# A change to a kernel

A Trainium2 kernel in raw Bass. Each change is traced through the code before it is run; then its result is given, and at the end why.

## The inputs

From the reference program:

~~~python
D_MODEL = 1024
BATCH = 1
SEQ = 256
DEPTH = 2
CHUNK = 64
Q_BLOCK = 128
HEAD_DIM = 64
N_HEADS_TOTAL = D_MODEL // HEAD_DIM
N_HEADS_B = N_HEADS_TOTAL // 4
N_HEADS_A = (N_HEADS_TOTAL - N_HEADS_B) // 2
N_HEADS_C = N_HEADS_TOTAL - N_HEADS_A - N_HEADS_B
DIFF_QK_DIM = HEAD_DIM // 2
DIFF_V_DIM = HEAD_DIM
WIDTH_A = N_HEADS_A * HEAD_DIM
WIDTH_B = N_HEADS_B * DIFF_V_DIM
WIDTH_C = N_HEADS_C * HEAD_DIM
B_QK_WIDTH = N_HEADS_B * 2 * DIFF_QK_DIM
D_MIX = WIDTH_A + WIDTH_B + WIDTH_C
IN_COLS = 3 * WIDTH_A + 2 * B_QK_WIDTH + WIDTH_B + 3 * WIDTH_C
LEFT_CHUNKS = 8
BAND = (LEFT_CHUNKS + 1) * CHUNK
REL_CLIP = 128
D_FF = 2816
NORM_EPS = 1e-6
NEG_INF = -1e30
FFN_RESIDUAL_WEIGHT = 0.5
MEM_LEN = 256
NSA_HEADS = 8
NSA_GROUPS = 2
NSA_HEAD_DIM = 64
CMP_BLOCK = 32
CMP_STRIDE = 16
CMP_HIDDEN = 4 * NSA_HEAD_DIM
SEL_BLOCK = 64
N_SEL = 16
WINDOW = 512
NSA_QBLOCK = 64
FORCE_SCORE = 1e4
GLA_HEADS = 4
GLA_HEAD_DK = 64
GLA_HEAD_DV = 128
GLA_RANK = 16
GLA_TAU = 16.0
def setup_inputs(seed=0):
    out = dict(first_inputs(seed))
    for name, value in second_inputs(seed + 1).items():
        if name != "x":
            out[name + "_2"] = value
    return out
def setup_inputs(seed=0):
    import zlib
    import numpy as np
    out = dict(_drawn_inputs(seed))
    spreads = {}
    factors = {'diff_lambda_q1': 3.687,
     'diff_lambda_k1': 8.0,
     'mem_2': 2.956,
     'ln_mix_2': 8.0,
     'b_merge_2': 8.0,
     'nsa_q_norm_2': 8.0,
     'nsa_k_norm_2': 8.0,
     'cmp_pe_2': 30.772,
     'gla_b_gate_2': 8.0,
     'gla_norm_2': 8.0,
     'mem_norm_2': 8.0,
     'mem_w_kv_2': 2.824,
     'mem_q_norm_2': 8.0,
     'mem_k_norm_2': 8.0,
     'ln_mlp_2': 5.934}
    for name, (base, spread) in spreads.items():
        noise = np.random.default_rng([zlib.crc32(name.encode()), seed]).standard_normal(out[name].shape)
        drawn = base * np.exp(spread * noise) if base else spread * noise
        out[name] = jnp.asarray(drawn.astype(out[name].dtype))
    for name, factor in factors.items():
        out[name] = (out[name] * factor).astype(out[name].dtype)
    return out
~~~

## The kernel

This version passes the check below. Parts that the changes do not touch are left out, as marked.

~~~python
import math
from collections import Counter
from contextlib import ExitStack
from dataclasses import dataclass
from typing import Any
import numpy as np
import concourse.bass as bass
from concourse import mybir
F32 = mybir.dt.float32
F32R = mybir.dt.float32r
I32 = mybir.dt.int32
ALU = mybir.AluOpType
ACT = mybir.ActivationFunctionType
AX = mybir.AxisListType
P = 128
S = 256
MT = S // P
D = 1024
KD = D // P
L = 2
EPS = 1e-6
BIG = 1e30
HUGE = 3e38
PIECE = 1024
RING = 7
RING_HI = 5
AHEAD = 4
D_FF = 2816
FFN_STRIPS = D_FF // 256
NA, NB = 6, 4
COLS1 = 3072
QKV_A, QKV_B, QKV_C = 768 + 1152, 0, 768
OUT_ORDER = (3, 4, 5, 6, 7, 0, 1, 2)
FFN_PIECES = FFN_STRIPS * 6
PIECES1 = 2 * FFN_PIECES + COLS1 // 512 * 4 + KD
MLP_STRIPS = 4096 // 512
N_CMP = 15
PIECES2 = 2 * 4 + 13 * 4 + 12 + KD + MLP_STRIPS * 8
PIECES = L * (PIECES1 + PIECES2)
LEVELS = (128, 64, 32, 16, 8, 4, 2, 1)
SCORE, TURNED, OUT = (4, 5), 6, 7
SEG = ((0, P), (P, S))
BLOCKS = (0, P, 2 * P)
HEAD_COL = {"stick": QKV_C, "band": QKV_A}
NSA_UNITS = 17
# ... lines 46 to 49 left out
    def between(n=1):
        for _ in range(n):
            if work:
                order.append(work.pop(0))
# ... lines 54 to 82 left out
BRANCHES = (2, 0, 1)
# ... lines 84 to 133 left out
def mix2_pieces():
    steps = [step for step in mix2_order() if step[0] in ("strip", "rows")]
    return {step: i for i, step in enumerate(steps)}
# ... lines 137 to 158 left out
def f32(a):
    return a.bitcast(F32)
def flat(a):
    return a.rearrange("p a b -> p (a b)")
def tiles(a):
    return a.rearrange("p (m c) -> p m c", m=MT)
SEMAPHORES = (
# ... lines 166 to 186 left out
def memory(nc, T, stack):
    def sb(name, shape, dtype=F32):
        return stack.enter_context(nc.sbuf_tensor(name, list(shape), dtype))
    with nc.sbuf_tensor("raw", [P, RING, PIECE], F32) as raw:
        pass
    lo = sb("lo", [P, RING, PIECE], F32R)
    return Memory(
# ... lines 194 to 202 left out
        soft=sb("soft", [P, 2, 2, 512]),
# ... lines 204 to 209 left out
        psum=stack.enter_context(nc.psum_tensor("psum", [P, 8, 512], F32)),
    )
class Views:
    def __init__(self, M):
        big, special, extra, consts, small = M.big, M.special, M.extra, M.consts, M.small
        at = [0]
        def cell(n):
            at[0] += n
            assert at[0] <= 500, at
            return small[:, at[0] - n:at[0]]
# ... lines 220 to 233 left out
        self.work_post = tiles(big[:, 4096:6144])
        self.x_cells = (cell(2), cell(2), cell(2))
        self.scale = self.x_cells[2]
        self.f_cells = (cell(2), cell(2), cell(2), cell(2))
        self.eps = cell(1)
        self.inv_freq = cell(8)
        self.pre1 = special[:, 3328:3376].rearrange("p (l i k) -> p l i k", l=L, i=3)
        self.pre2 = special[:, 5600:5648].rearrange("p (l i k) -> p l i k", l=L, i=3)
        self.pos_i = small[:, 500:503].bitcast(I32)
        self.pos_f = small[:, 504:507]
        self.trig_flat = extra[:, 1872:1920]
        self.trig = self.trig_flat.rearrange("p (f m i) -> p f m i", f=2, m=3)
        self.hid = [extra[:, 512 + 128 * i:640 + 128 * i] for i in range(3)]
        self.stat = [[cell(8) for _ in range(3)] for _ in range(2)]
        self.z1 = tiles(big[:, 0:6144])
        self.post = [big[:, 6144 + 1024 * i:7168 + 1024 * i] for i in range(3)]
        self.band = big[:, 9216:10752].rearrange("p (h k) -> p h k", h=NA)
        self.alibi = special[:, 0:1024].rearrange("p (h k) -> p h k", h=NB)
        self.lam_in = special[:, 1056:1184].rearrange("p (i k) -> p i k", i=4)
        self.lam_c = special[:, 1184:1186]
        self.subln = special[:, 1216:1280]
        self.lam_t = special[:, 1280:1312]
        self.ob = special[:, 1536:2048]
        self.ob2 = special[:, 2048:2560]
        self.lb = [special[:, 2560 + 384 * i:2944 + 384 * i] for i in range(2)]
        self.lams = cell(8)
        self.c_ratio = [cell(2), cell(2)]
        self.r0 = cell(8)
        self.ob_cells = (cell(8), cell(8), cell(8))
        self.masks_flat = special[:, 0:1024]
        self.masks = self.masks_flat.rearrange("p (i q) -> p i q", i=8)
        self.b_merge = special[:, 1024:4096]
        self.gain12 = special[:, 4096:4864]
        self.gla_gain = special[:, 4864:4865]
        self.w2 = special[:, 4992:5248].rearrange("p (k e d) -> p k e d", k=2, e=2)
        self.w_gate = special[0:16, 5248:5504]
        self.pe_rows = special[:, 5504:5536].rearrange("p (k j) -> p k j", k=2)
        self.b_gate = special[:, 5560:5562]
        self.mem_gain = special[:, 5568:5570]
        self.cmp_gain = special[0:32, 5824:5888]
        self.znq = tiles(big[:, 0:2048])
        self.zz = tiles(big[:, 2048:2640])
        self.gqk = tiles(big[:, 2640:3664])
        self.gv = tiles(big[:, 3664:4688])
        self.gr = tiles(big[:, 4688:5712])
# ... lines 279 to 295 left out
        self.q_buf = M.memkv[:, :, :].rearrange("p m c -> p (m c)").rearrange("p (l t) -> p l t", l=8)
        self.softf = M.soft[:, :, :, :].rearrange("p a b c -> p (a b c)")
        self.mem_sq, self.head_sq = [flat(M.qT), flat(M.kT)], tiles(self.softf[:, 1024:2048])
        self.vb = extra[:, 0:512]
# ... lines 300 to 304 left out
        self.pct = extra[:, 1568:1824]
        self.gates = extra[:, 1824:1872].rearrange("p (m c) -> p m c", m=MT)
        self.glow = self.pct[0:16, :]
        self.kcn = extra[0:32, 1920:1984]
        self.tmp32 = extra[0:32, 1984:2048]
        self.tmp_v = self.hid[1][:, 0:64]
        self.mn16, self.sum16, self.inv16 = cell(16), cell(16), cell(16)
        self.cells24 = (cell(24), cell(24), cell(24))
        self.cells8 = (cell(8), cell(8), cell(8))
        self.m_cells = (cell(2), cell(2), cell(2))
        self.k_cells = (cell(8), cell(8), cell(8))
        self.c_cells = (cell(1), cell(1), cell(1))
# ... lines 317 to 337 left out
    def piece():
        c = n["piece"]
        n["piece"] += 1
        slot, slot_hi = c % RING, c % RING_HI
        if c >= RING:
            sp.wait_ge(sem["used"], c - RING + 1)
        sp.dma_start(M.raw[:, slot, :], T["stream"][c]).then_inc(landed[slot], 16)
    def load(target, source, name="par"):
        for _ in range(3):
            piece()
        sp.dma_start(target, source).then_inc(sem[name], 16)
    def first_mixer(layer):
        if layer:
            sp.wait_ge(sem["x"], 12 * layer)
        for i in range(3):
            load(V.post[i], T["post1"][layer, i].partition_broadcast(P))
        load(M.special[:, 0:1024], T["special1"])
        load(V.lam_in, T["lams"][layer].partition_broadcast(P))
        load(V.lam_c, T["lam_const"][layer].partition_broadcast(P))
        load(V.subln, T["subln"][layer].partition_broadcast(P))
        load(V.band, T["band"][layer])
# ... lines 359 to 415 left out
def in_mixer(c):
    block, at = divmod(c, PIECES1) if c < L * PIECES1 else divmod(c - L * PIECES1, PIECES2)
    if c < L * PIECES1:
        return FFN_PIECES + 6 <= at < PIECES1 - FFN_PIECES - 4
    return 8 <= at < PIECES2 - 8 * MLP_STRIPS - 4
def pool_program(M, sem):
    pool = M.nc.gpsimd
    for c in range(PIECES):
        slot, slot_hi = c % RING, c % RING_HI
        pool.wait_ge(sem["hi"], c + 1)
        parts = 4 if in_mixer(c) else 1
        for i in range(parts):
            w = slice(i * PIECE // parts, (i + 1) * PIECE // parts)
            t = pool.tensor_tensor(M.lo[:, slot, w], M.raw[:, slot, w], f32(M.hi[:, slot_hi, w]), ALU.subtract)
        t.then_inc(sem["lo"], 1)
def pe_program(M, V, sem):
    pe, psum, hi, lo = M.nc.tensor, M.psum, M.hi, M.lo
    h_hi, h_lo, y_hi, y_lo, soft, qT, kT = M.h_hi, M.h_lo, M.y_hi, M.y_lo, M.soft, M.qT, M.kT
    n = Counter()
    free = {0: None, 1: None, "turned": None, "out": None}
    def nxt(name, k=1):
        n[name] += k
        return n[name]
    def wait_free(bank):
        if free[bank]:
            pe.wait_ge(sem[free[bank][0]], free[bank][1])
    def product(out, lhs_hi, lhs_lo, rhs_hi, rhs_lo, start, stop):
        pe.matmul(out, lhs_hi, rhs_hi, start=start, stop=False)
        pe.matmul(out, lhs_hi, rhs_lo, start=False, stop=False)
        return pe.matmul(out, lhs_lo, rhs_hi, start=False, stop=stop)
    def strip_piece(c, j, a_hi, a_lo, bank, feats=None):
        pe.wait_ge(sem["lo"], c + 1)
        slot, slot_hi = c % RING, c % RING_HI
        if feats is not None:
            pe.wait_ge(sem["xlo"], 8 * feats + 4 + j + 1)
        for i in range(2):
            k = 2 * j + i
            for m in range(MT):
                w = slice(i * 512, i * 512 + 512)
                t = product(psum[:, bank + m, :], a_hi[:, k, m * P:m * P + P], a_lo[:, k, m * P:m * P + P],
                            hi[:, slot_hi, w], lo[:, slot, w], k == 0, k == KD - 1)
        t.then_inc(sem["used"], 1)
    def rows_tile(c, m, kt, a_hi, a_lo, bank, start, stop):
        slot, slot_hi = c % RING, c % RING_HI
        for i in range(2):
            w = slice(i * 512, i * 512 + 512)
            t = product(psum[:, bank + 2 * m + i, :], a_hi[:, kt, m * P:m * P + P], a_lo[:, kt, m * P:m * P + P],
                        hi[:, slot_hi, w], lo[:, slot, w], start, stop)
        return t
    def rows(c, kt, a_hi, a_lo, bank, start, stop=False):
        pe.wait_ge(sem["lo"], c + 1)
        for m in range(MT):
            t = rows_tile(c, m, kt, a_hi, a_lo, bank, start, stop)
        t.then_inc(sem["used"], 1)
    def half_rows(c, m, kt, a_hi, a_lo, bank, stop):
        if m == 0:
            pe.wait_ge(sem["lo"], c + 1)
        t = rows_tile(c, m, kt, a_hi, a_lo, bank, False, stop)
        if m:
            t.then_inc(sem["used"], 1)
        elif stop:
            t.then_inc(sem["f"], 1)
    def last_rows(c, kts, a_hi, a_lo, bank, turn, ylo={}):
        for m in range(MT):
            for i, kt in enumerate(kts):
                if m and i == len(kts) - 1 and turn:
                    turn()
                if m == 0 and i in ylo:
                    pe.wait_ge(sem["ylo"], ylo[i])
                half_rows(c + i, m, kt, a_hi, a_lo, bank, i == len(kts) - 1)
# ... lines 486 to 498 left out
    def enter(src, banks, ready, until, c, tile_piece, pair_of):
        f = n["feats"]
        for m in range(MT):
            for j in range(4):
                pe.wait_ge(sem["lo"], c + j + 1)
                pe.wait_ge(sem["xlo"], 8 * f + 4 * m + pair_of(j) + 1)
                t = tile_piece(c + j, m, j)
                if m:
                    t.then_inc(sem["used"], 1)
                elif j > 1:
                    turned_tile(src, 1, range(2 * j - 4, 2 * j - 2), banks, ready, until)
        n["feats"] += 1
    def strip_tile(c, m, j):
        slot, slot_hi = c % RING, c % RING_HI
        for i in range(2):
            k, w = 2 * j + i, slice(i * 512, i * 512 + 512)
            t = product(psum[:, m, :], h_hi[:, k, m * P:m * P + P], h_lo[:, k, m * P:m * P + P],
                        hi[:, slot_hi, w], lo[:, slot, w], k == 0, k == KD - 1)
        return t
    def turn_x(banks):
        stage = n["stage"]
        turned_tile(M.x, 0, range(4), banks, "x" if stage else "x_in", 4 * (stage - 1))
    def enter_stage(c, banks):
        stage = n["stage"]
        n["stage"] += 1
        enter(M.x, banks, "x" if stage else "x_in", 4 * (stage - 1), c, strip_tile, lambda j: j)
# ... lines 525 to 541 left out
        def project(c, s):
            second = s == n0 + 1
            if not second:
                pe.wait_ge(sem["prod"], s - (s == n0 + 2))
            for j in range(4):
                strip_piece(c + j, j, h_hi, h_lo, 2 if second else 0)
        def turn(s):
            bank = 4 if s == n0 else 2
            pe.wait_ge(sem["prod"], s + 1)
            if s > n0 + 1:
                pe.wait_ge(sem["ylo"], s)
            for i in range(kts):
                for m in range(MT):
                    t = pe.transpose(psum[:, bank + i // 2, (i % 2) * S + m * P:(i % 2) * S + m * P + P],
                                     V.work_prod[:, m, i * P:i * P + P], V.ident)
            t.then_inc(sem["turned"], 1)
        def down(c, s):
            pe.wait_ge(sem["ylo"], s + 1)
            for i in range(kts):
                rows(c + i, (s - n0) % 2 * kts + i, y_hi, y_lo, 4, s == n0 and i == 0)
# ... lines 562 to 578 left out
    def turn_qk(kind):
        for i, (src, col, count, _, _) in enumerate(V.qk_jobs(kind, M)):
            slot = i % 2
            wait_free(slot)
            for k in range(count):
                for m in range(MT):
                    t = pe.transpose(psum[:, SCORE[slot], k * S + m * P:k * S + m * P + P],
                                     src[:, m, col + k * P:col + k * P + P], V.ident)
            t.then_inc(sem["qkt"], 1)
            free[slot] = ("qk", nxt("qk"))
    def turn_blocks(slot, cols):
        pe.wait_ge(sem["prob"], nxt("prob"))
        wait_free("turned")
        for i, col in enumerate(cols):
            t = pe.transpose(psum[:, TURNED, i * P:i * P + P], soft[:, slot, 0, col:col + P], V.ident)
        t.then_inc(sem["pturn"], 1)
        free["turned"] = ("pt", nxt("taken"))
    def causal_outs(first, v, col, start):
        for i in range(2):
            pe.wait_ge(sem["pt"], nxt("pt"))
        for block, toks in ((0, slice(0, P)), (1, slice(P, S)), (2, slice(P, S))):
            for g in range(2):
                t = pe.matmul(psum[64 * g:64 * g + 64, OUT, col + toks.start:col + toks.stop], v[g][:, block // 2, :],
                              soft[:, (first + g) % 2, 1, block * P:block * P + P], start=start and block < 2,
                              stop=block != 1, skip_group_check=True)
                if block == 2:
                    t.then_inc(sem["o"], 1)
    def pair_of_scores(first, blocks):
        wait_free(first)
        wait_free(1 - first)
        for i, (cols, weights, moving) in enumerate(blocks):
            for g in range(2):
                half = slice(64 * g, 64 * g + 64)
                t = pe.matmul(psum[:, SCORE[(first + g) % 2], cols], weights[half], moving[half], start=True, stop=True)
                if i == len(blocks) - 1:
                    t.then_inc(sem["score"], 1)
    def causal_scores(first, q, k, ready):
        pe.wait_ge(sem["qk"], ready)
        pair_of_scores(first, ((slice(0, P), q[:, 0:P], k[:, 0:P]), (slice(P, P + S), q[:, P:S], k)))
        for g in range(2):
            free[(first + g) % 2] = ("mn", nxt("mn", 2))
    def mix1(layer, c0, turn_next):
        turned_qk = {}
        def diff_score(u):
            h, m, slot = u // 2, u % 2, u % 2
            keys = (m + 1) * P
            pe.wait_ge(sem["qk"], turned_qk["diff"])
            wait_free(0)
            for j in range(2):
                r = slice(32 * (2 * (h % 2) + j), 32 * (2 * (h % 2) + j) + 32)
                t = pe.matmul(psum[:, SCORE[j], 0:keys], qT[r, h // 2, m * P:m * P + P],
                              kT[r, h // 2, 0:keys], start=True, stop=True)
            t.then_inc(sem["score"], 1)
            free[0] = free[1] = ("mn", nxt("mn", 2))
        def diff_out(u):
            h, m, slot = u // 2, u % 2, u % 2
            pe.wait_ge(sem["pt"], nxt("pt"))
            if u == 0:
                pe.wait_ge(sem["z1"], layer + 1)
                wait_free("out")
            for i in range(m + 1):
                t = pe.matmul(psum[:, OUT, (4 * m + h) * 64:(4 * m + h) * 64 + 64], soft[:, slot, 1, i * P:i * P + P],
                              V.z1[:, i, QKV_B + 512 + 64 * h:QKV_B + 576 + 64 * h], start=i == 0, stop=i == m,
                              skip_group_check=True)
            t.then_inc(sem["o"], 1)
        def stick_scores(u):
            q, k = qT[:, u // 2, :], kT[:, u // 2, :]
            pe.wait_ge(sem["qk"], turned_qk["stick"])
            pair_of_scores(0, ((slice(0, S), k[:, 0:P], q), (slice(S, 384), k[:, P:S], q[:, P:S])))
            for slot in range(2):
                free[slot] = ("lsub", nxt("lsub"))
        def stick_turn(u):
            a = soft[:, u % 2, 0, 0:384]
            pe.wait_ge(sem["prob"], nxt("prob"))
            wait_free("turned")
            pe.matmul(psum[:, TURNED, 0:384], V.tri, a, start=True, stop=False, skip_group_check=True)
            pe.matmul(psum[:, TURNED, P:S], V.ones, a[:, S:384], start=False, stop=True,
                      skip_group_check=True).then_inc(sem["pturn"], 1)
            free["turned"] = ("logw", nxt("logw"))
            nxt("taken")
        def head_outs(kind, u):
            wait_free("out")
            at = HEAD_COL[kind] + 768 + 64 * u
            causal_outs(0, [V.z1[:, :, at + 64 * g:at + 64 * g + 64] for g in range(2)], S * (u // 2 % 2), True)
            free["out"] = ("y1lo", nxt("y1lo"))
        for step in mix1_order():
            what = step[0]
# ... lines 666 to 729 left out
        def evicted(i):
            before = i - 2
            if before < 0:
                return
            name = names[before]
            if name == "merge":
                pe.wait_ge(sem["z_merge"], 6 * layer + before - names.index("merge") + 1)
            else:
                pe.wait_ge(sem["z_" + name], layer + 1)
        def mem_score(u):
            slot = u % 2
            pe.wait_ge(sem["qk"], ready_qk["mem"])
            wait_free(slot)
            for m in range(MT):
                for k in range(2):
                    t = pe.matmul(psum[:, SCORE[slot], m * S + k * P:m * S + k * P + P], qT[:, u, m * P:m * P + P],
                                  kT[:, u, k * P:k * P + P], start=True, stop=True)
            t.then_inc(sem["score"], 1)
            free[slot] = ("mn", nxt("mn", 2))
        def mem_out(u):
            slot = u % 2
            pe.wait_ge(sem["pt"], nxt("pt"))
            if u == 0:
                pe.wait_ge(sem["z_mv"], layer + 1)
            wait_free("out")
            for k in range(2):
                t = pe.matmul(psum[:, OUT, 0:S], M.memkv[:, k, 512 + P * u:640 + P * u],
                              soft[:, slot, 1, k * S:k * S + S], start=k == 0, stop=k == 1)
            t.then_inc(sem["o"], 1)
            free["out"] = ("y2lo", nxt("y2lo"))
# ... lines 760 to 882 left out
        def nsa_turn(u):
            if u == 0:
                pe.wait_ge(sem["cprob"], layer + 1)
                wait_free("turned")
                for m in range(MT):
                    t = pe.transpose(psum[:, TURNED, m * P:m * P + P], V.pc[:, m * P:m * P + P], V.ident)
                t.then_inc(sem["cturn"], 1)
                free["turned"] = ("cpt", layer + 1)
                return
            turn_blocks(u % 2, BLOCKS)
        def nsa_outs(u):
            j, b = (u - 1) // 4, (u - 1) // 2 % 2
            col = S * (j % 2)
            wait_free("out")
            if b == 0:
                pe.wait_ge(sem["cpt"], layer + 1)
                pe.matmul(psum[:, OUT, col:col + S], V.vb[:, j * P:j * P + P], V.pct, start=True, stop=False,
                          skip_group_check=True)
            causal_outs(1, [V.zz[:, :, b * P + 64 * g:b * P + 64 * g + 64] for g in range(2)], col, False)
            if b:
                free["out"] = ("y2lo", nxt("y2lo"))
# ... lines 904 to 1029 left out
def act_program(M, V, sem, landed):
    act, psum, T = M.nc.scalar, M.psum, M.T
    y_hi, soft = M.y_hi, M.soft
    n = Counter()
    pturn = {0: None, 1: None}
    def nxt(name, k=1):
        n[name] += k
        return n[name]
    def own(instruction):
        instruction.then_inc(sem["act"], 1)
        act.wait_ge(sem["act"], nxt("act"))
    def load(target, source, name="par", **how):
        act.dma_start(target, source, **how).then_inc(sem[name], 16)
    def exp_and_ln():
        act.preload_act_table_set("natural_log_exp_and_others")
    def round_piece(c):
        if c >= PIECES or c < n["rounded"]:
            return
        n["rounded"] = c + 1
        slot, slot_hi = c % RING, c % RING_HI
        act.wait_ge(landed[slot], 16 * (c // RING + 1))
        if c >= RING_HI:
            act.wait_ge(sem["used"], c - RING_HI + 1)
        act.activation(M.hi[:, slot_hi, :], M.raw[:, slot, :], ACT.Copy).then_inc(sem["hi"], 1)
    def rsqrt(cells):
        v, t, y = cells
        act.wait_ge(sem["var"], nxt("var"))
        own(act.activation(t, v, ACT.Ln))
        act.activation(y, t, ACT.Exp, scale=-0.5).then_inc(sem["guess"], 1)
        return nxt("rstd")
    def feature_tile(gain, out_hi, banks, m):
        toks = slice(m * P, m * P + P)
        for pair, bank in enumerate(banks):
            act.wait_ge(sem["xt"], 8 * n["feats"] + 4 * m + pair + 1)
            for i in range(2):
                k = 2 * pair + i
                t = act.activation(out_hi[:, k, toks], psum[:, bank, i * P:i * P + P], ACT.Copy,
                                   scale=1.0 if gain is None else gain[:, k:k + 1])
            t.then_inc(sem["xhi"], 1)
        n["feats"] += m
    def features(gain, out_hi, banks, between=None, squares=None):
        for m in range(MT):
            feature_tile(gain, out_hi, banks, m)
            if m == 0 and between:
                between()
        for m in range(MT if squares else 0):
            squares(m)
    def x_features(gain, banks, between=None):
        stage = n["stage"]
        n["stage"] += 1
        def squares(m):
            act.wait_ge(sem["x" if stage else f"x_in{m}"], 4 * stage - 2 + 2 * m if stage else 16)
            t = act.activation(V.work_sq[:, m, :], M.x[:, m, :], ACT.Square, accum_out=V.x_cells[0][:, m:m + 1])
            if m:
                t.then_inc(sem["ss"], 1)
        features(gain, M.h_hi, banks, between, squares)
        return rsqrt(V.x_cells)
    def row_squares(bank, m, done):
        act.wait_ge(sem[done[0]], done[1])
        act.activation(V.work_sq[:, m, :], flat(psum[:, bank + 2 * m:bank + 2 * m + 2, :]), ACT.Square,
                       accum_out=V.f_cells[0][:, m:m + 1]).then_inc(sem["fss"], 1)
        nxt("fss")
    def row_guess(m):
        ss, _, t, y = (a[:, m:m + 1] for a in V.f_cells)
        act.wait_ge(sem["fss"], n["fss"])
        own(act.activation(t, ss, ACT.Ln, scale=1.0 / D, bias=V.eps))
        act.activation(y, t, ACT.Exp, scale=-0.5).then_inc(sem["fguess"], 1)
    def last_rows(c, n_kt, bank, norm):
        round_piece(c + AHEAD)
# ... lines 1099 to 1104 left out
        def between():
            if norm:
                row_squares(bank, 1, ("used", c + n_kt))
            round_piece(c + n_kt + 3)
            if norm:
                row_guess(1)
            round_piece(c + n_kt + 4)
        return between
    def feed_forward(c, strips, gated, n0, rstd, once=None):
# ... lines 1114 to 1116 left out
        def project(c, s):
# ... lines 1118 to 1125 left out
            for m in range(MT):
                t = act.activation(act_s[:, m, :], psum[:, bank + m, 0:width], ACT.Silu if gated else ACT.Relu,
                                   scale=V.scale[:, m:m + 1])
            t.then_inc(sem["silu"], 1)
        def turn(c, s):
            bank = 4 if s == n0 else 2
            out = y_hi[:, (s - n0) % 2 * kts:(s - n0) % 2 * kts + kts, :]
            act.wait_ge(sem["turned"], s + 1)
            act.wait_ge(sem["used"], c)
            act.activation(flat(out), flat(psum[:, bank:bank + kts // 2, :]), ACT.Copy).then_inc(sem["yhi"], 1)
# ... lines 1136 to 1143 left out
            for i in range(kts):
                round_piece(c + 4 + i + AHEAD)
            c += 4 + kts
            if once:
                once(s - n0)
        turn(c, n0 + strips - 1)
        if gated:
            exp_and_ln()
        else:
            for i in range(kts):
                round_piece(c + i + AHEAD)
            c += kts
        return c + 4, last_rows(c, 4, 4, gated)
    def turn_qk(kind):
        for i, (_, _, count, target, scale) in enumerate(V.qk_jobs(kind, M)):
            act.wait_ge(sem["qkt"], nxt("qkt"))
            act.activation(flat(target), psum[:, SCORE[i % 2], 0:count * S], ACT.Copy,
                           scale=scale).then_inc(sem["qk"], 1)
    def exponentials(slot, segments):
        prob = soft[:, slot, 0, :]
        mn, total = V.stat[slot][0:2]
        for i, (col, width) in enumerate(segments):
            w = slice(col, col + width)
            act.wait_ge(sem["mn"], nxt("mn"))
            t = act.activation(prob[:, w], prob[:, w], ACT.Exp, scale=-1.0, bias=mn[:, i:i + 1],
                               accum_out=total[:, i:i + 1])
        t.then_inc(sem["exp"], 1)
    def high_part(out, src, done, name, scale=1.0):
        act.wait_ge(sem[done[0]], done[1])
        act.activation(out, src, ACT.Copy, scale=scale).then_inc(sem[name], 1)
    def take(dst, bank, y, done):
        for m in range(MT):
            t = act.activation(dst[:, m, :], psum[:, bank + m, 0:dst.shape[2]], ACT.Copy, scale=y[:, m:m + 1])
        t.then_inc(sem[done], 1)
    def mix1(layer, c0, rstd):
        def stick_logs(u):
            slot = u % 2
            a = soft[:, slot, 0, 0:384]
            act.wait_ge(sem["score"], n["score"])
            if pturn[slot]:
                act.wait_ge(sem["pturn"], pturn[slot])
            own(act.activation(a, psum[:, SCORE[slot], 0:384], ACT.Abs))
            own(act.activation(a, a, ACT.Exp, scale=-1.0))
            act.activation(a, a, ACT.Ln, bias=1.0).then_inc(sem["exp"], 1)
        for step in mix1_order():
            what = step[0]
            if what == "strip":
                round_piece(c0 + 4 * step[1] + step[2] + AHEAD)
            elif what == "take" and step[1] == 0:
                act.wait_ge(sem["lamp"], layer + 1)
                act.activation(V.lams[:, 2:4], V.lams[:, 0:2], ACT.Exp).then_inc(sem["lame"], 1)
            elif what == "take" and step[1] % 2:
                i = step[1]
                act.wait_ge(sem["used"], c0 + 4 * i + 4)
                act.wait_ge(sem["rstd"], rstd)
                take(V.z1[:, :, i * 512:i * 512 + 512], 2, V.scale, f"z{i}")
            elif what == "qk":
                turn_qk(step[1])
            elif what == "unit":
                kind, t = step[1:]
                units = 8 if kind == "diff" else 6
                if t < units:
                    n["score"] += 1
                    if kind == "stick":
                        stick_logs(t)
                    elif kind == "diff":
                        keys = (t % 2 + 1) * P
                        exponentials(t % 2, ((0, keys), (S, keys)))
                    elif t % 2 == 0:
                        exponentials(0, SEG)
                        exponentials(1, SEG)
                if 0 <= t - 1 < units:
                    pturn[(t - 1) % 2] = nxt("pturn")
                if kind == "diff" and 0 <= t - 2 < units:
                    nxt("o")
                elif kind != "diff" and t % 2 and t >= 3:
                    pair = (t - 3) // 2
                    kt, col = (0 if kind == "band" else 5) + pair, S * (pair % 2)
                    high_part(y_hi[:, kt, :], psum[:, OUT, col:col + S], ("o", nxt("o", 2)), "y1hi")
                if kind == "stick" and 0 <= t - 1 < units:
                    w = soft[:, (t - 1) % 2, 1, 0:384]
                    act.wait_ge(sem["logw"], nxt("logw"))
                    act.activation(w, w, ACT.Exp).then_inc(sem["w"], 1)
            elif what == "diff_norm" and step[1] == 0:
                rsqrt(V.ob_cells)
            elif what == "diff_norm" and step[1] == 2:
# ... lines 1230 to 1237 left out
    def mix2(layer, c0, rstd):
# ... lines 1239 to 1242 left out
        def squares(src, scratch, ss):
            for m in range(MT):
                for h in range(4):
                    t = act.activation(scratch[:, m, P * h:P * h + P], src[:, m, P * h:P * h + P], ACT.Square,
                                       accum_out=ss[:, 4 * m + h:4 * m + h + 1])
            t.then_inc(sem["ss"], 1)
        def mem_step(i):
# ... lines 1250 to 1264 left out
        def gla_step(i):
            if i == 0:
                turn_qk("gla")
            elif i == 2:
# ... lines 1269 to 1271 left out
                own(act.activation(ab, ab, ACT.Exp, scale=-1.0))
                act.activation(ab, ab, ACT.Ln, bias=1.0).then_inc(sem["gsig"], 1)
            elif i == 3:
                act.wait_ge(sem["og"], 4 * layer + 4)
# ... lines 1276 to 1286 left out
        for step in mix2_order():
# ... lines 1288 to 1333 left out
            elif what == "decay":
                hp, i = step[1:]
                if i in (1, 2):
                    e = V.decays[i - 1]
                    act.wait_ge(sem["diff"], nxt("diff"))
                    own(act.activation(e, e, ACT.Abs))
                    act.activation(e, e, ACT.Exp, scale=-1.0 / 16).then_inc(sem["decay"], 1)
            elif what == "nsa":
                i = step[1]
                if i == 1:
                    a = V.hid[1]
                    act.wait_ge(sem["cdve"], 8 * layer + 2)
                    act.activation(a, a, ACT.Exp, scale=-2.0 * math.sqrt(2.0 / math.pi)).then_inc(sem["cact"], 1)
                elif i == 3:
                    rsqrt([a[0:32, :] for a in V.c_cells])
                elif i == 5:
                    act.wait_ge(sem["gclip"], layer + 1)
                    act.activation(V.gates, V.gates, ACT.Exp, scale=-1.0).then_inc(sem["gexp"], 1)
                elif i == 6:
                    turn_qk("nsa")
            elif what == "nsa_unit":
                t = step[1]
                if t == 0:
                    act.wait_ge(sem["cshift"], layer + 1)
                    act.activation(V.pc, V.pc, ACT.Exp, scale=-1.0).then_inc(sem["cexp"], 1)
                elif t % 2 and t < NSA_UNITS:
                    exponentials(1, SEG)
# ... lines 1361 to 1387 left out
    def rotations(s):
        if s == 8:
            act.wait_ge(sem["angles"], 1)
            act.activation(V.trig_flat, V.hid[0][:, 0:48], ACT.Sin)
# ... lines 1392 to 1431 left out
def dve_program(M, V, sem):
    dve, psum, x = M.nc.vector, M.psum, M.x
    y_hi, y_lo, soft = M.y_hi, M.y_lo, M.soft
# ... lines 1435 to 1437 left out
    def nxt(name, k=1):
        n[name] += k
        return n[name]
    def wait_used(table, slot):
        if table[slot]:
            dve.wait_ge(sem[table[slot][0]], table[slot][1])
    def own(instruction):
        instruction.then_inc(sem["dve"], 1)
        dve.wait_ge(sem["dve"], nxt("dve"))
    def rsqrt(cells):
        v, t, y = cells
        dve.wait_ge(sem["guess"], nxt("guess"))
        own(dve.tensor_tensor(t, y, y, ALU.mult))
        own(dve.tensor_tensor(t, t, v, ALU.mult))
        own(dve.tensor_scalar(t, t, -0.5, 1.5, ALU.mult, ALU.add))
        dve.tensor_tensor(y, y, t, ALU.mult).then_inc(sem["rstd"], 1)
        return nxt("rstd")
    def variance(cells, width):
        ss = cells[0]
        dve.tensor_scalar(ss, ss, 1.0 / width, EPS, ALU.mult, ALU.add).then_inc(sem["var"], 1)
    def root(cells, width):
        variance(cells, width)
        return rsqrt(cells)
    def feature_tile(gain, out_hi, out_lo, banks, m):
        toks = slice(m * P, m * P + P)
        for pair, bank in enumerate(banks):
# ... lines 1464 to 1474 left out
    def features(gain, out_hi, out_lo, banks, between=None):
        for m in range(MT):
            feature_tile(gain, out_hi, out_lo, banks, m)
            if m == 0 and between:
                between()
    def x_features(gain, banks, between=None):
        features(gain, M.h_hi, M.h_lo, banks, between)
        dve.wait_ge(sem["ss"], nxt("ss"))
        return root(V.x_cells, D)
    def row_gain(gain, bank, m):
        ss, v = (a[:, m:m + 1] for a in V.f_cells[0:2])
        f = flat(psum[:, bank + 2 * m:bank + 2 * m + 2, :])
        dve.wait_ge(sem["fss"], nxt("fss"))
        dve.tensor_scalar(v, ss, 1.0 / D, EPS, ALU.mult, ALU.add)
        own(dve.tensor_tensor(f, f, gain, ALU.mult))
    def row_add(bank, m):
        v, t, y = (a[:, m:m + 1] for a in V.f_cells[1:4])
        dve.wait_ge(sem["fguess"], nxt("fguess"))
        own(dve.tensor_scalar(t, y, v, y, ALU.mult, ALU.mult))
        own(dve.tensor_scalar(y, t, 3.0, y, ALU.subtract, ALU.mult))
        for half in range(2):
            w = slice(512 * half, 512 * half + 512)
            dve.scalar_tensor_tensor(x[:, m, w], psum[:, bank + 2 * m + half, :], y, x[:, m, w], ALU.mult,
                                     ALU.add).then_inc(sem["x"], 1)
    def add_norm(gain, bank):
        row_gain(gain, bank, 0)
        row_add(bank, 0)
        def second_tile():
            row_gain(gain, bank, 1)
            row_add(bank, 1)
        return second_tile
    def add_plain(bank, m, done):
        dve.wait_ge(sem[done[0]], done[1])
        for half in range(2):
            w = slice(512 * half, 512 * half + 512)
            dve.tensor_tensor(x[:, m, w], x[:, m, w], psum[:, bank + 2 * m + half, :], ALU.add).then_inc(sem["x"], 1)
    def feed_forward(c, strips, gated, n0, rstd, gain, once=None):
        kts = 2 if gated else 4
# ... lines 1513 to 1515 left out
        def product(s):
            bank = 2 if s == n0 + 1 else 0
            dve.wait_ge(sem["silu"], s + 1)
            if s:
                dve.wait_ge(sem["turned"], s)
            if s == n0:
                dve.wait_ge(sem["rstd"], rstd)
            for m in range(MT):
                t = dve.scalar_tensor_tensor(prod_s[:, m, :], psum[:, bank + m, col:col + width], V.scale[:, m:m + 1],
                                             act_s[:, m, :], ALU.mult, ALU.mult)
            t.then_inc(sem["prod"], 1)
        def low(s):
            bank = 4 if s == n0 else 2
            kt = slice((s - n0) % 2 * kts, (s - n0) % 2 * kts + kts)
            dve.wait_ge(sem["yhi"], s + 1)
            dve.tensor_tensor(flat(y_lo[:, kt, :]), flat(psum[:, bank:bank + kts // 2, :]), f32(flat(y_hi[:, kt, :])),
                              ALU.subtract).then_inc(sem["ylo"], 1)
# ... lines 1533 to 1545 left out
    def low_part(out, src, high, name_hi, name_lo):
        dve.wait_ge(sem[name_hi], nxt(name_hi))
        dve.tensor_tensor(out, src, f32(high), ALU.subtract).then_inc(sem[name_lo], 1)
    def minima(slot, tables, segments, scores=None):
        prob, mn = soft[:, slot, 0, :], V.stat[slot][0]
        dve.wait_ge(sem["score"], nxt("score"))
        wait_used(prob_used, slot)
        for i, ((col, width), table) in enumerate(zip(segments, tables)):
            w = slice(col, col + width)
            dve.tensor_tensor_reduce(prob[:, w], scores[i] if scores else psum[:, SCORE[slot], w], table, 1.0, HUGE,
                                     ALU.add, ALU.min, mn[:, i:i + 1]).then_inc(sem["mn"], 1)
    def normalise(slot, segments, gates):
        prob = soft[:, slot, 0, :]
        total, inverse = V.stat[slot][1:3]
        dve.wait_ge(sem["exp"], nxt("exp"))
        own(dve.reciprocal(inverse[:, 0:len(segments)], total[:, 0:len(segments)]))
        for i, (col, width) in enumerate(segments):
            w = slice(col, col + width)
            t = dve.tensor_scalar(prob[:, w], prob[:, w], inverse[:, i:i + 1], gates[i] if gates else None, ALU.mult,
                                  ALU.mult if gates else ALU.bypass)
        t.then_inc(sem["prob"], 1)
    def take_turned(slot, width):
        dve.wait_ge(sem["pturn"], nxt("pturn"))
        prob_used[slot] = ("pturn", n["pturn"])
        wait_used(pt_used, slot)
        dve.tensor_copy(soft[:, slot, 1, 0:width], psum[:, TURNED, 0:width]).then_inc(sem["pt"], 1)
    def take(dst, bank, y, done):
        for m in range(MT):
            t = dve.tensor_scalar(dst[:, m, :], psum[:, bank + m, 0:dst.shape[2]], y[:, m:m + 1], None, ALU.mult)
        t.then_inc(sem[done], 1)
    def mix1(layer, c0, rstd):
        minus_lam = V.lams[:, 5:6]
        o3 = V.ob.rearrange("p (g d) -> p g d", d=64)
        q3 = V.ob2.rearrange("p (g d) -> p g d", d=64)
        def score(kind, u):
            if kind == "stick":
                n["score"] += 1
            elif kind == "diff":
                h, m = u // 2, u % 2
                keys = (m + 1) * P
                table = V.alibi[:, h, (1 - m) * P:(1 - m) * P + keys]
                minima(u % 2, (table, table), ((0, keys), (S, keys)), [psum[:, bank, 0:keys] for bank in SCORE])
            elif u % 2 == 0:
                minima(0, (V.band[:, u, P:S], V.band[:, u, :]), SEG)
        def finish(kind, u):
            slot = u % 2
            if kind == "band":
                normalise(slot, SEG, None)
            elif kind == "diff":
                h, m = u // 2, u % 2
                keys = (m + 1) * P
                prob = soft[:, slot, 0, :]
                total, inverse = V.stat[slot][1:3]
                dve.wait_ge(sem["exp"], nxt("exp"))
                own(dve.reciprocal(inverse[:, 0:2], total[:, 0:2]))
                dve.tensor_scalar(V.c_ratio[slot][:, 0:1], total[:, 0:1], inverse[:, 1:2], minus_lam, ALU.mult,
                                  ALU.mult).then_inc(sem["dve"], 1)
                dve.tensor_copy(V.r0[:, 4 * m + h:4 * m + h + 1], inverse[:, 0:1])
                dve.wait_ge(sem["dve"], nxt("dve"))
                dve.scalar_tensor_tensor(prob[:, 0:keys], prob[:, S:S + keys], V.c_ratio[slot][:, 0:1],
                                         prob[:, 0:keys], ALU.mult, ALU.add).then_inc(sem["prob"], 1)
            else:
                zt, a = psum[:, SCORE[slot], 0:384], soft[:, slot, 0, 0:384]
                dve.wait_ge(sem["exp"], nxt("exp"))
                own(dve.scalar_tensor_tensor(V.lb[slot], zt, 0.0, a, ALU.min, ALU.subtract))
                dve.tensor_tensor(a, V.lb[slot], zt, ALU.subtract).then_inc(sem["lsub"], 1)
                dve.wait_ge(sem["lsub"], nxt("lsub"))
                for col in (0, S):
                    t = dve.tensor_tensor(a[:, col:col + P], a[:, col:col + P], V.strict, ALU.mult)
                t.then_inc(sem["prob"], 1)
        def turn(kind, u):
            slot = u % 2
            if kind != "stick":
                take_turned(slot, (u % 2 + 1) * P if kind == "diff" else 384)
                return
            dve.wait_ge(sem["pturn"], nxt("pturn"))
            prob_used[slot] = ("pturn", n["pturn"])
            wait_used(pt_used, slot)
            dve.tensor_tensor(soft[:, slot, 1, 0:384], V.lb[slot], psum[:, TURNED, 0:384],
                              ALU.add).then_inc(sem["logw"], 1)
        def late(u):
            w = soft[:, u % 2, 1, 0:384]
            dve.wait_ge(sem["w"], nxt("w"))
            for col in (0, S):
                t = dve.tensor_tensor(w[:, col:col + P], w[:, col:col + P], V.strict, ALU.mult)
            t.then_inc(sem["pt"], 1)
        def outs(kind, u):
            for slot in range(2):
                pt_used[slot] = ("o", nxt("o"))
            kt, col = (0 if kind == "band" else 5) + u // 2, S * (u // 2 % 2)
            low_part(y_lo[:, kt, :], psum[:, OUT, col:col + S], y_hi[:, kt, :], "y1hi", "y1lo")
        def diff_norm(i):
            if i == 0:
# ... lines 1639 to 1642 left out
                own(dve.tensor_tensor(q3, o3, o3, ALU.mult))
                own(dve.tensor_reduce(V.ob_cells[0], q3, AX.X, ALU.add))
                n["ob"] = root(V.ob_cells, 64)
            elif i == 1:
# ... lines 1647 to 1652 left out
        for step in mix1_order():
            what = step[0]
            if what == "take" and step[1] % 2 == 0:
                i = step[1]
                dve.wait_ge(sem["used"], c0 + 4 * i + 4)
                dve.wait_ge(sem["rstd"], rstd)
                take(V.z1[:, :, i * 512:i * 512 + 512], 0, V.scale, f"z{i}")
                if i == 0:
                    dve.wait_ge(sem["lame"], layer + 1)
# ... lines 1662 to 1684 left out
    def rotate(q4, cos, sin, tmps):
        x1, x2 = q4[..., 0:8], q4[..., 8:16]
        dve.tensor_tensor(tmps[0], x1, cos, ALU.mult)
        dve.tensor_tensor(tmps[1], x2, sin, ALU.mult)
        dve.tensor_tensor(tmps[2], x2, cos, ALU.mult)
        own(dve.tensor_tensor(tmps[3], x1, sin, ALU.mult))
        dve.tensor_tensor(x1, tmps[0], tmps[1], ALU.subtract)
        return dve.tensor_tensor(x2, tmps[2], tmps[3], ALU.add)
    def mix2(layer, c0, rstd):
# ... lines 1694 to 1698 left out
        done = {}
# ... lines 1700 to 1746 left out
        def mem_unit(t):
            if t < 4:
# ... lines 1749 to 1751 left out
                wait_used(prob_used, slot)
                dve.wait_ge(sem["rstd"], done["mq"])
                for m in range(MT):
                    w = slice(m * S, m * S + S)
                    dve.tensor_scalar(prob[:, w], psum[:, SCORE[slot], w], V.cells8[2][:, 4 * m + u:4 * m + u + 1],
                                      HUGE, ALU.mult, ALU.min, accum_out=mn[:, m:m + 1]).then_inc(sem["mn"], 1)
            if 0 <= t - 1 < 4:
                take_turned((t - 1) % 2, 512)
# ... lines 1760 to 1820 left out
        def gla_unit(hp, t):
# ... lines 1822 to 1825 left out
            if t < 4:
# ... lines 1827 to 1836 left out
                if part:
                    dve.tensor_reduce(V.att_flat.rearrange("p (h q) -> p h q", h=2), by_query, AX.X,
                                      ALU.add).then_inc(sem["att"], 1)
                else:
                    own(dve.tensor_reduce(prod[:, :, 4, :], by_query[:, :, :, 0:4], AX.X, ALU.add))
        def nsa_step(i):
            h_, a_, b_ = V.hid
            h4 = V.hid[0].rearrange("p (k e n) -> p k e n", k=2, e=2)
            def chain(instruction):
                instruction.then_inc(sem["cdve"], 1)
                dve.wait_ge(sem["cdve"], nxt("cdve"))
# ... lines 1848 to 1876 left out
            elif i == 4:
# ... lines 1878 to 1883 left out
                dve.wait_ge(sem["z_z3"], layer + 1)
                dve.tensor_scalar(V.gates, V.zz[:, :, 256:280], -80.0, None, ALU.max).then_inc(sem["gclip"], 1)
            elif i == 5:
                dve.wait_ge(sem["gexp"], layer + 1)
# ... lines 1888 to 1944 left out
        def branch(b, m):
# ... lines 1946 to 1953 left out
            if b == 0:
                dve.tensor_tensor(V.merged[:, m, :], V.merged[:, m, :], g, ALU.add).then_inc(sem["branch"], 1)
                return
            for half in range(2):
                w = slice(512 * half, 512 * half + 512)
                dve.tensor_tensor(V.merged[:, m, w], V.merged[:, m, w], g[:, w], ALU.add).then_inc(sem["merged"], 1)
        for step in mix2_order():
            what = step[0]
# ... lines 1962 to 2023 left out
                def second_tile():
                    dve.wait_ge(sem["used"], c)
                    branch(1, 1)
# ... lines 2027 to 2070 left out
    def query_gain(layer, s):
        if s == 6:
            dve.wait_ge(sem["par"], 16 * (8 * L + 9 * (layer + 1)))
            dve.tensor_scalar(V.mem_gain[:, 0:1], V.mem_gain[:, 0:1], -128.0 ** -0.5, None,
                              ALU.mult).then_inc(sem["gains"], 1)
    def between_strips(layer, s):
        if layer == 0:
            rotations(s - 1)
        tables(layer, s)
# ... lines 2080 to 2102 left out
def build(nc, T):
    with ExitStack() as stack:
        M = memory(nc, T, stack)
        V = Views(M)
        sem = {name: stack.enter_context(nc.semaphore("s_" + name)) for name in SEMAPHORES}
        landed = [stack.enter_context(nc.semaphore(f"s_landed{i}")) for i in range(RING)]
        sp_program(M, V, sem, landed)
        pool_program(M, sem)
        pe_program(M, V, sem)
        act_program(M, V, sem, landed)
        dve_program(M, V, sem)
def pieces_of(w, cols):
    K, N = w.shape
    per = PIECE // cols
    a = w.reshape(K // P // per, per, P, N // cols, cols)
    return a.transpose(3, 0, 2, 1, 4).reshape(-1, P, PIECE)
def ffn_pieces(up, down, strips, rows_per):
    u = up.reshape(strips, 4, P, PIECE)
    d = down.reshape(strips, rows_per, P, PIECE)
    out = [u[0], u[1]]
    for i in range(2, strips):
        out += [u[i], d[i - 2]]
    return np.concatenate(out + [d[-2], d[-1]])
def swiglu_pieces(gate, up, down):
    both = np.concatenate([gate.reshape(D, FFN_STRIPS, 256), up.reshape(D, FFN_STRIPS, 256)], 2).reshape(D, -1)
    return ffn_pieces(pieces_of(both, 512), pieces_of(down, 1024), FFN_STRIPS, 2)
def stream_of(a):
    parts = []
    for l in range(L):
        w = a["w_in"][l]
        A, B, C = 384, 256, 384
# ... lines 2134 to 2164 left out
    keys = np.arange(S)[None, :]
# ... lines 2166 to 2191 left out
def by_tile(g):
    return np.ascontiguousarray(np.swapaxes(g.reshape(g.shape[:-1] + (-1, P)), -1, -2))
def kernel(**inputs):
# ... lines 2195 to 2201 left out
    arrays = {
# ... lines 2203 to 2216 left out
        "gain12": np.concatenate([np.tile(a["nsa_q_norm_2"], (1, 8)), np.tile(a["nsa_k_norm_2"][:, 1], (1, 2)),
                                  np.tile(a["nsa_k_norm_2"][:, 2], (1, 2))], 1),
# ... lines 2219 to 2224 left out
    for name, v in arrays.items():
        feed[f"in_{name}"] = np.ascontiguousarray(v)
        T[name] = nc.dram_tensor(f"in_{name}", v.shape, mybir.dt.from_np(v.dtype), kind="ExternalInput").ap()
    T["out"] = nc.dram_tensor("out", (1, S, D), F32, kind="ExternalOutput").ap()
# ... lines 2229 to 2231 left out
~~~

## The check

Each version is built for the chip and then run in the instruction-level simulator with its race detector on. The run must end, and the outputs must be finite and agree with the reference within bounds. A version can fail by a data race, a semaphore race, a deadlock, NaN or inf, wrong values, a read of memory that it has not written, or a refusal by the build. The simulator fills memory that was never written with NaN and refuses most reads of bytes that still belong to an earlier tile.

## Change 1, to the kernel above

~~~diff
--- before.py
+++ after.py
@@ -257,6 +257,7 @@
         self.ob2 = special[:, 2048:2560]
         self.lb = [special[:, 2560 + 384 * i:2944 + 384 * i] for i in range(2)]
         self.lams = cell(8)
+        self.unused = cell(2)
         self.c_ratio = [cell(2), cell(2)]
         self.r0 = cell(8)
         self.ob_cells = (cell(8), cell(8), cell(8))
@@ -629,7 +630,7 @@
                 t = pe.matmul(psum[:, SCORE[j], 0:keys], qT[r, h // 2, m * P:m * P + P],
                               kT[r, h // 2, 0:keys], start=True, stop=True)
             t.then_inc(sem["score"], 1)
-            free[0] = free[1] = ("mn", nxt("mn", 2))
+            free[0], free[1] = ("mn", nxt("mn", 2)), ("prob", n["prob"] + 1 + (u > 0))
         def diff_out(u):
             h, m, slot = u // 2, u % 2, u % 2
             pe.wait_ge(sem["pt"], nxt("pt"))
@@ -1159,14 +1160,14 @@
             act.wait_ge(sem["qkt"], nxt("qkt"))
             act.activation(flat(target), psum[:, SCORE[i % 2], 0:count * S], ACT.Copy,
                            scale=scale).then_inc(sem["qk"], 1)
-    def exponentials(slot, segments):
+    def exponentials(slot, segments, second=None):
         prob = soft[:, slot, 0, :]
         mn, total = V.stat[slot][0:2]
         for i, (col, width) in enumerate(segments):
             w = slice(col, col + width)
             act.wait_ge(sem["mn"], nxt("mn"))
-            t = act.activation(prob[:, w], prob[:, w], ACT.Exp, scale=-1.0, bias=mn[:, i:i + 1],
-                               accum_out=total[:, i:i + 1])
+            out = second if i and second is not None else prob[:, w]
+            t = act.activation(out, prob[:, w], ACT.Exp, scale=-1.0, bias=mn[:, i:i + 1], accum_out=total[:, i:i + 1])
         t.then_inc(sem["exp"], 1)
     def high_part(out, src, done, name, scale=1.0):
         act.wait_ge(sem[done[0]], done[1])
@@ -1208,7 +1209,7 @@
                         stick_logs(t)
                     elif kind == "diff":
                         keys = (t % 2 + 1) * P
-                        exponentials(t % 2, ((0, keys), (S, keys)))
+                        exponentials(t % 2, ((0, keys), (S, keys)), psum[:, SCORE[1], 0:keys])
                     elif t % 2 == 0:
                         exponentials(0, SEG)
                         exponentials(1, SEG)
@@ -1561,8 +1562,8 @@
         own(dve.reciprocal(inverse[:, 0:len(segments)], total[:, 0:len(segments)]))
         for i, (col, width) in enumerate(segments):
             w = slice(col, col + width)
-            t = dve.tensor_scalar(prob[:, w], prob[:, w], inverse[:, i:i + 1], gates[i] if gates else None, ALU.mult,
-                                  ALU.mult if gates else ALU.bypass)
+            t = dve.tensor_scalar(prob[:, w], prob[:, w], inverse[:, i:i + 1], gates[i] if gates else 0.0, ALU.mult,
+                                  ALU.mult if gates else ALU.add, accum_out=V.unused[:, i:i + 1])
         t.then_inc(sem["prob"], 1)
     def take_turned(slot, width):
         dve.wait_ge(sem["pturn"], nxt("pturn"))
@@ -1602,7 +1603,7 @@
                                   ALU.mult).then_inc(sem["dve"], 1)
                 dve.tensor_copy(V.r0[:, 4 * m + h:4 * m + h + 1], inverse[:, 0:1])
                 dve.wait_ge(sem["dve"], nxt("dve"))
-                dve.scalar_tensor_tensor(prob[:, 0:keys], prob[:, S:S + keys], V.c_ratio[slot][:, 0:1],
+                dve.scalar_tensor_tensor(prob[:, 0:keys], psum[:, SCORE[1], 0:keys], V.c_ratio[slot][:, 0:1],
                                          prob[:, 0:keys], ALU.mult, ALU.add).then_inc(sem["prob"], 1)
             else:
                 zt, a = psum[:, SCORE[slot], 0:384], soft[:, slot, 0, 0:384]
~~~

### Trace

1. The hunks in order:
 - `self.unused = cell(2)` takes two fp32 columns of `small` and shifts the later cells by two.
 - In `diff_score`, `free[1]` becomes a `prob` target. `free[0]` keeps its `mn` target.
 - `exponentials` gains `second`, a destination for segment 1.
 - `mix1` on ScalarE passes `psum[:, SCORE[1], 0:keys]` as `second`, which is bank 5.
 - `normalise` gains op1 add with 0.0 when there are no gates, and an accumulator output into `V.unused`.
 - The diff `finish` on VectorE reads its second map from bank 5 instead of `prob[:, S:S + keys]`.

2. Cells. The printed `cell` calls before the new one give 6 + 8 + 1 + 8 + 48 + 8 = 79, and `unused` makes 81. The later ones are c_ratio 4, r0 8, ob 24, the three 16s 48, cells24 72, cells8 24, m 6, k 24 and c 3, which reaches 294. Some of `Views.__init__` is left out, so the exact total is not visible, but the `assert` allows 500. The new cells hold no input and nobody reads them. No overlap arises, since `cell` only advances.

3. `normalise` arithmetic. In `mem_unit`, the existing `tensor_scalar` with op1 `ALU.min` accumulates its minimum into `mn`, so op1 serves as the reduction. Without gates the new form gives `prob * inverse + 0.0`, the same value, with a sum into `unused`. With gates it multiplies as before and accumulates a product nobody reads. That product is of values no larger than about one, so it stays finite. `SEG` has two segments and `unused` has two columns, so index i = 1 fits. Successive calls all write it from VectorE, with the `own(dve.reciprocal(...))` wait between calls. Nothing here fails on the printed lines.

4. Legality of the new PSUM operands. ScalarE may write PSUM with a 4-byte dtype, and `psum` is F32. Width `keys` is 128 or 256, inside the 512 columns of a bank. The VectorE instruction now has one PSUM tensor input (bank 5) and one SBUF input (`prob[:, 0:keys]`), within the limit of one PSUM tensor input. The scalar `c_ratio` is in SBUF. The operands are legal.

5. Data path for a single unit, u = 0. `diff_score(0)` writes banks 4 and 5, columns 0:128, then increments `score`. `minima` reads both banks into `soft[:, 0, 0, 0:128]` and `soft[:, 0, 0, 256:384]`, with an `mn` increment each, reaching base + 2. ScalarE waits `mn` for base + 1 and runs segment 0 in place. It then waits for base + 2 and writes segment 1 into bank 5, after the minima read of bank 5. `t.then_inc(sem["exp"], 1)` follows, and VectorE waits on `exp` before reading bank 5 and raising `prob`. Within the unit the chain is ordered and the numbers are right.

6. Does anything keep unit 1's scores out of bank 5 while unit 0's exponential lives there? The lifetime of bank 5 now runs from the score matmul to `prob` of the same unit. The new record is `("prob", n["prob"] + 1 + (u > 0))` in `free[1]`. The printed body of `diff_score` has the waits `pe.wait_ge(sem["qk"], turned_qk["diff"])` and `wait_free(0)`, then the loop over j = 0, 1 that writes `SCORE[0]` and `SCORE[1]`. There is no `wait_free(1)`. The old code needed only slot 0, since both entries held the same `mn` target. Now the entry for bank 5 is recorded and not consulted here.

7. Could another PE wait supply it? The PE unit dispatch is among the left-out lines of `mix1`. The turn for unit u is `turn_blocks`, which waits `sem["prob"]` with `nxt("prob")`.
 - If the turn of u - 1 came before the score of u, `n["prob"]` would be base + u, and unit u's own `prob` would be base + u + 1.
 - The written target adds one more for u > 0. It matches unit u's `prob` only where the turn of u - 1 is still ahead, that is score(u), then turn(u - 1).
 - The old `mn` wait points the same way: after a `prob` wait of u - 1 it would have been redundant. The ScalarE side likewise counts `pturn` for t - 1 after the exponentials of t.
 So PE reaches `diff_score(1)` without having waited for `prob` of unit 0. `diff_out` waits on `pt` of a still earlier unit and supplies nothing.

8. Trip u = 1, with `mn` and `prob` counted from the start of diff. `free[0]` is `mn` = 2, and `free[1]` is `prob` = 1. PE passes at `mn` = 2 and writes bank 4, then bank 5, columns 0:256. ScalarE's segment 1 exponential of unit 0 is released by the same `mn` = 2 and writes bank 5, columns 0:128. No semaphore runs between those two writes in either direction. VectorE's `scalar_tensor_tensor` of unit 0 reads bank 5 after `exp` = 1, and PE's write is unordered with that too. The Trainium skill's PSUM page says any two different engines among these on one bank and 32-partition quadrant at once raise `PSUM_COLLISION`, and both accesses here span all partitions.

9. Middle trip u = 4: score(4) waits `mn` = 8, the value that releases the exponential of unit 3 into bank 5, while `prob` = 4 is due later. Trip u = 7 waits `mn` = 14 with the same gap. The fault recurs on all seven successor units of each layer.

10. After the last unit, `free[1]` holds `prob` = 8. The next user of slot 1 through `turn_qk` or `pair_of_scores` calls `wait_free` on it, and VectorE raises that count in `finish(7)` from its own chain. With the order found in step 7 this is met without a cycle, so no deadlock appears.

11. Weighing. Cells, operand legality and the accumulator change close. The missing wait leaves PE's bank 5 write for unit u + 1 unordered with ScalarE's write and VectorE's read for unit u, on any schedule. Wrong values would be a consequence, but the race detector should meet the unordered access first. The one reservation is the left-out dispatch order, which step 7 infers from the counts. The forecast is a data race on PSUM bank 5.

Verdict before the run: it fails with a data race (chance of passing: 5 in 100).

### Result

The version failed with a data race.

~~~text
PsumBankConflict: PSUM bank conflict (core 0): PE WRITE(psum) and the earlier Activation WRITE(psum) both use PSUM bank 5, partitions 0-31, and nothing orders them: the earlier instruction is Activation instruction #163 and engine PE is only synchronized with Activation instructions through #160.
Prior Instruction I-14304 : ACT Activation wait:S[s_mn]>=2 out=[dt.float32@psum_set+2560:[[4096, 128], [1, 128]], dt.float32@small_set+32:[[512, 128], [1, 1]]] in=[dt.float32@soft_set+256:[[2048, 128], [1, 128]], dt.float32@small_set+24:[[512, 128], [1, 1]], -1, 0] func=ActivationFunctionType.Exp  update:S[s_exp]++1
Current Instruction I-4246 :  PE Matmult out=[dt.float32@psum_set+2560:[[4096, 128], [1, 256]]] in=[dt.float32@kT_set+32768:[[1024, 32], [1, 256]], dt.float32@qT_set+32896:[[1024, 32], [1, 128]]] start_tensor_calc=True stop_tensor_calc=True tile_size=(32, 128) tile_position=(32, 0)  update:S[s_score]++1
~~~

## Trying a fix

Steps 6 to 8 found this fault. `psum_set+2560` is bank 5. Activation #163, released by `s_mn` >= 2, is the second exponential of unit 0, 128 columns wide. The PE matmul, 256 wide, is `diff_score(1)` at j = 1. The recorded `free[1]` needs `wait_free(1)`.

~~~diff
--- before.py
+++ after.py
@@ -626,4 +626,5 @@
             pe.wait_ge(sem["qk"], turned_qk["diff"])
             wait_free(0)
+            wait_free(1)
             for j in range(2):
                 r = slice(32 * (2 * (h % 2) + j), 32 * (2 * (h % 2) + j) + 32)
~~~

Unit u + 1 now waits for `prob` of unit u, raised after the VectorE read of bank 5, which itself follows `exp`. Both old accesses are ordered before the matmul. The new risk is a deadlock if VectorE places `finish(u)` after the minima of u + 1; that order is left out. The targets 1 and 2 for the first units fit the score-before-turn order. A fault in the accumulator form could still show, but passing is likelier. Chance of passing: 85 in 100.

The patched version gave wrong values.

~~~text
output 0 (1, 256, 1024): relative error 2.895e-01 (under 2e-2 is asked for); farthest at (0, 2, 735): 15.793395042419434 for -50.37358856201172
~~~

### A second try, on top of the first

The bank conflict is gone and the run ends, so the first cause held; a fault that it hid now shows. The message names no instruction, so the cause is an inference: -50.37 became 15.79 or the reverse, with relative error 0.29. Two changed places do arithmetic. The diff path only moves the second map to bank 5. `normalise` adds `accum_out`, and then op1 likely names the reduction and the second scalar its start. `mem_unit` fits that: `HUGE` with `ALU.min` starts a minimum and leaves the products alone. With `ALU.mult` and `gates[i]` the gate then enters only `V.unused`, and `prob` stays ungated. Without gates, adding 0.0 is harmless under either reading. Step 3 assumed both uses at once. The repair has to apply the gate to the output, so only the ungated form may keep the accumulator.

~~~diff
--- before.py
+++ after.py
@@ -1564,6 +1564,7 @@
         for i, (col, width) in enumerate(segments):
             w = slice(col, col + width)
+            how = {} if gates else {"accum_out": V.unused[:, i:i + 1]}
             t = dve.tensor_scalar(prob[:, w], prob[:, w], inverse[:, i:i + 1], gates[i] if gates else 0.0, ALU.mult,
-                                  ALU.mult if gates else ALU.add, accum_out=V.unused[:, i:i + 1])
+                                  ALU.mult if gates else ALU.add, **how)
         t.then_inc(sem["prob"], 1)
     def take_turned(slot, width):
~~~

The gated call is again exactly the call of the passing version, so the gates reach `prob`. The ungated call keeps its sum in `V.unused` and yields `prob * inverse` whether op1 acts on the elements or only on the reduction. No count, wait or cell changes, so no new race or deadlock is expected. What remains is that the wrong values come from the diff map in bank 5, which the code gives little reason to suspect. Chance of passing: 88 in 100.

The patched version passed the check.

The run bears out both patches together: `wait_free(1)` cures the bank conflict by adding the missing order, and restoring the gated call cures the wrong values. It gives up the accumulator in the gated form; the ungated one stays. How op1 acts with an accumulator is still inferred from the outcome, and the callers that pass gates are in left-out lines. The patched version was not run on a chip.

## Why change 1 failed

Two faults lay in the change.

The first is decided by ordering on a PSUM bank and quadrant, the rule in the Trainium skill's PSUM page. Before the change both exponentials stayed in `soft`, and `minima` was the last reader of banks 4 and 5, so one `mn` wait covered both. A chip could be harmed: accesses that overlap in time raise `PSUM_COLLISION`, and new scores can replace exponentials still to be read.

The second showed once that order was in place. An accumulator output on `tensor_scalar` cannot be taken as a free extra beside a gate in the second scalar. The runs fit op1 then being only the reduction, with the second scalar as its start, so that the output misses the gate. Taking the accumulator off the gated call alone ended the wrong values. Before the change that call had no accumulator, and op1 applied `gates[i]` to `prob`.

The trace in hindsight. The forecast of a data race was right. Step 6 decided it by finding `wait_free(0)` without `wait_free(1)`, and step 8 named the very pair reported.

Step 3 is where the trace failed. It read op1 as the reduction in `mem_unit`, yet held that with gates the new form "multiplies as before", and closed with "Nothing here fails on the printed lines". Step 11 repeats the slip when it says that the accumulator change closes. The race hid this fault.

Step 7 inferred the left-out PE dispatch order from counts. The message confirms the missing order for units 0 and 1, while the later trips of step 9 did not show in a message. Step 10's finding of no deadlock is supported by the patched version, which waits on the recorded `prob` targets and ends.

To carry over. When a later stage starts to reuse a PSUM bank as scratch, check that the next writer of that bank is ordered after the last access to the scratch data, by a wait on that access or by a chain of waits that includes it. A record such as `free[1]` orders nothing until a `wait_free(1)` consults it. When an accumulator output is added to an instruction, check again what its second operation does to the main output.
